# A change to a kernel

A Trainium2 kernel in raw Bass. Each change is traced through the code before it is run; then its result is given, and at the end why.

## The inputs

From the reference program:

~~~python
D_MODEL = 1024
BATCH = 1
SEQ = 256
DEPTH = 2
N_A_LAYERS = DEPTH // 2
N_B_LAYERS = DEPTH - N_A_LAYERS
N_DENSE_LAYERS = (DEPTH + 1) // 2
N_MOE_LAYERS = DEPTH // 2
HGRN_EXPAND = 128
HGRN_HEADS = D_MODEL // HGRN_EXPAND
HGRN_DK = HGRN_EXPAND
HGRN_DV = D_MODEL // HGRN_HEADS
HGRN_CHUNK = 64
SWA_HEAD_DIM = 64
SWA_Q_HEADS = D_MODEL // SWA_HEAD_DIM
SWA_KV_HEADS = 4
SWA_GROUP = SWA_Q_HEADS // SWA_KV_HEADS
WINDOW = 128
REL_BUCKETS = 32
REL_MAX_DIST = 128
D_FF_DENSE = 2816
N_EXPERTS = 8
TOP_K = 2
D_FF_EXPERT = 3584
MOE_BLOCK = 256
NORM_EPS = 1e-6
kernel_name = 'hybrid_hgrn2_swa_yoco_moe'
_drawn_inputs = setup_inputs
def setup_inputs(seed: int = 0) -> dict:
    key = jax.random.key(seed)
    ks = jax.random.split(key, 24)
    D = D_MODEL
    f32 = jnp.float32
    def w(k, shape, fan_in):
        return jax.random.normal(k, shape, f32) * (fan_in ** -0.5)
    def gain(k, shape):
        return 1.0 + 0.05 * jax.random.normal(k, shape, f32)
    q_width = SWA_Q_HEADS * SWA_HEAD_DIM
    kv_width = 2 * SWA_KV_HEADS * SWA_HEAD_DIM
    return {
        'x': jax.random.normal(ks[0], (BATCH, SEQ, D), f32),
        'hgrn_w_in': w(ks[1], (N_A_LAYERS, D, 4 * D), D),
        'hgrn_lb': 0.1 * jax.random.normal(ks[2], (DEPTH + 1, D), f32),
        'hgrn_gnorm': gain(ks[3], (N_A_LAYERS, HGRN_DV)),
        'hgrn_w_out': w(ks[4], (N_A_LAYERS, D, D), D),
        'swa_w_q': w(ks[5], (N_B_LAYERS, D, q_width), D),
        'swa_q_gain': gain(ks[6], (N_B_LAYERS, SWA_HEAD_DIM)),
        'swa_sink': jax.random.normal(ks[7], (N_B_LAYERS, SWA_Q_HEADS), f32),
        'swa_w_o': w(ks[8], (N_B_LAYERS, q_width, D), q_width),
        'kv_norm': gain(ks[9], (D,)),
        'kv_w': w(ks[10], (D, kv_width), D),
        'k_gain': gain(ks[11], (SWA_HEAD_DIM,)),
        'rel_bias': 0.5 * jax.random.normal(ks[12], (REL_BUCKETS, SWA_Q_HEADS), f32),
        'attn_norm': gain(ks[13], (DEPTH, D)),
        'ffn_norm': gain(ks[14], (DEPTH, D)),
        'ffn_w_gate': w(ks[15], (N_DENSE_LAYERS, D, D_FF_DENSE), D),
        'ffn_w_up': w(ks[16], (N_DENSE_LAYERS, D, D_FF_DENSE), D),
        'ffn_w_down': w(ks[17], (N_DENSE_LAYERS, D_FF_DENSE, D), D_FF_DENSE),
        'moe_router': w(ks[18], (N_MOE_LAYERS, D, N_EXPERTS), D),
        'moe_w_gate': w(ks[19], (N_MOE_LAYERS, N_EXPERTS, D, D_FF_EXPERT), D),
        'moe_w_up': w(ks[20], (N_MOE_LAYERS, N_EXPERTS, D, D_FF_EXPERT), D),
        'moe_w_down': w(ks[21], (N_MOE_LAYERS, N_EXPERTS, D_FF_EXPERT, D), D_FF_EXPERT),
    }
def setup_inputs(seed=0):
    import zlib
    import numpy as np
    out = dict(_drawn_inputs(seed))
    spreads = {}
    factors = {}
    for name, (base, spread) in spreads.items():
        noise = np.random.default_rng([zlib.crc32(name.encode()), seed]).standard_normal(out[name].shape)
        drawn = base * np.exp(spread * noise) if base else spread * noise
        out[name] = jnp.asarray(drawn.astype(out[name].dtype))
    for name, factor in factors.items():
        out[name] = (out[name] * factor).astype(out[name].dtype)
    return out
~~~

## The kernel

This version passes the check below. Parts that the changes do not touch are left out, as marked.

~~~python
import math
import itertools
from contextlib import ExitStack
import numpy as np
import concourse.bass as bass
from concourse import mybir
P = 128
D = 1024
KT = D // P
T = 256
TT = T // P
HEADS, HD = 8, 128
CH = 64
NCH = T // CH
QH, KVH, AD = 16, 4, 64
GRP = QH // KVH
WIN = 128
BUCKETS, MAX_DIST = 32, 128
# ... lines 19 to 25 stand in the diff
RAW, SPLIT = 6, 3
LEAD = 2
N_IN, N_OUT, N_FF, N_DOWN, N_K, N_Q, N_V, N_O = 16, 4, 2 * FF // 256, FF // 256, 1, 4, 1, 4
C_OUT = N_IN
C_FF = C_OUT + N_OUT
C_DOWN = C_FF + N_FF
# ... lines 32 to 34 left out
C_O = C_V + N_V
C_MOE = C_O + N_O
CAP, GRPS, GTOK = 96, 3, 32
SUPERS = ((0, 384), (1536, 512))
N_UP, N_DN = 4 * KT, FE // 256
N_LOADS = N_UP + N_DN
LOAD_SIZES = [4 * SUPERS[i // (2 * KT)][1] for i in range(N_UP)] + [2 * D] * N_DN
LOAD_ENDS = list(itertools.accumulate(LOAD_SIZES))
RING = LOAD_ENDS[-1] // 3
# ... lines 44 to 46 left out
for _sup in range(2):
    for _half in range(2):
        _done = PHASE_END[-1] if PHASE_END else 0
        _step = 2 if _half and FAST[_sup] else 1
        UP_USED += [_done + kt // _step + 1 for kt in range(KT)]
        PHASE_END.append(_done + KT // _step)
UP_STEPS = PHASE_END[-1]
PAIRS = KT // 2
# ... lines 55 to 65 left out
MAX_ITEMS = 13
# ... lines 67 to 93 left out
def build_program(nc, a, out):
    f32, f32r = mybir.dt.float32, mybir.dt.float32r
    i32, u32 = mybir.dt.int32, mybir.dt.uint32
    ALU, ACT, AX = mybir.AluOpType, mybir.ActivationFunctionType, mybir.AxisListType
    MUL, ADD, SUB = ALU.mult, ALU.add, ALU.subtract
# ... lines 99 to 116 left out
    def up_source(e, i):
        sup, half, kt = i // (2 * KT), i // KT % 2, i % KT
        at, n = SUPERS[sup]
# ... lines 120 to 127 left out
    ctx = ExitStack()
    with ctx:
        def sb(stack, name, shape, dt=f32):
            return stack.enter_context(nc.sbuf_tensor(name, shape, dt))
# ... lines 132 to 135 left out
        with ExitStack() as over:
            sums = sb(over, "sums", [P, 4, 4 * 256])
        ht_hi = sb(ctx, "ht_hi", [P, KT, T], f32r)
        ht_lo = sb(ctx, "ht_lo", [P, KT, T], f32r)
        xs = sb(ctx, "xs", [P, TT, D])
# ... lines 141 to 143 left out
        with ExitStack() as over:
            up_part = sb(over, "up_part", [P, 2, 256])
            xsum = sb(over, "xsum", [P, 4, PAIRS, GTOK])
        gain_row = sb(ctx, "gain_row", [P, D])
# ... lines 148 to 150 left out
        sink = sb(ctx, "sink", [P, QH])
        rel = sb(ctx, "rel", [BUCKETS, QH])
        router = sb(ctx, "router", [P, KT, E])
        bias_row = sb(ctx, "bias_row", [QH, 3 * P])
        tok_sum = sb(ctx, "tok_sum", [P, 4, TT])
        tok_rstd = sb(ctx, "tok_rstd", [P, 4, TT])
        rstd_row = sb(ctx, "rstd_row", [P, T])
# ... lines 158 to 161 left out
        rstd = sb(ctx, "rstd", [P, 32])
        lb = sb(ctx, "lb", [P, 8, 8])
        items = sb(ctx, "items", [1, 32], i32)
        end_base = sb(ctx, "end_base", [P, 1])
        end_pos = sb(ctx, "end_pos", [P, TT, 2])
# ... lines 167 to 175 stand in the diff
        gT = sb(s, "gT", [P, HEADS, T])
        eT = sb(s, "eT", [P, HEADS, T])
        q_from = [sb(s, f"q_from{j}", [P, HEADS, NCH - 1 - j, CH]) for j in range(NCH - 1)]
        val = sb(s, "val", [P, TT, D])
        og = sb(s, "og", [P, TT, D])
# ... lines 181 to 184 left out
        s.close()
        s = ExitStack()
        mid_hi = sb(s, "mid_hi", [P, FF // P, T], f32r)
        mid_lo = sb(s, "mid_lo", [P, FF // P, T], f32r)
        ff_silu = sb(s, "ff_silu", [P, 2, 512])
        ff_hid = sb(s, "ff_hid", [P, 2, 512])
# ... lines 191 to 199 stand in the diff
        kv_hi = sb(kvs, "kv_hi", [P, KT, T], f32r)
        kv_lo = sb(kvs, "kv_lo", [P, KT, T], f32r)
        kvs.close()
        pairs = ExitStack()
        prs.append(sb(pairs, "pr1", [P, 12, P]))
        pTs.append(sb(pairs, "pT1", [P, 12, P]))
        pairs.close()
        over_kv = sb(s, "over_kv", [P, 2 * KT * T])
        kk = pTs[0][:, 0:4, :].rearrange("p (t k) c -> p t (k c)", t=TT)
        ksq = prs[0][:, 0:4, :].rearrange("p (t k) c -> p t (k c)", t=TT)
        k2 = prs[0][:, 4:12, :].rearrange("p (t g) (i e) -> p t g i e", t=TT, i=2)
        mx = sb(s, "mx", [P, KVH, TT, GRP])
        negm = sb(s, "negm", [P, KVH, TT, GRP])
# ... lines 213 to 226 stand in the diff
        pos = sb(ctx, "pos", [P, TT, 2])
# ... lines 228 to 258 stand in the diff
        hi_ready = sem("hi_ready")
        split_ready = sem("split_ready")
        chunk_used = sem("chunk_used")
        tile_done = sem("tile_done")
        params_loaded = sem("params_loaded")
        router_loaded = sem("router_loaded")
        consts_loaded = sem("consts_loaded")
        x_loaded = [sem(f"x_loaded{t}") for t in range(TT)]
        stats_ready = sem("stats_ready")
        act_own = sem("act_own")
        dve_own = sem("dve_own")
        pool_own = sem("pool_own")
        turned = sem("turned")
# ... lines 272 to 282 left out
        h_part = sem("h_part")
# ... lines 284 to 321 left out
        logits_full = sem("logits_full")
# ... lines 323 to 339 left out
        first_sel = sem("first_sel")
# ... lines 341 to 347 left out
        hidT_ready = sem("hidT_ready")
# ... lines 349 to 368 left out
        pool_pace = sem("pool_pace")
# ... lines 370 to 373 left out
        def split_view(buf, c, width):
            return buf[:, c % SPLIT, :].rearrange("p (k c) -> p k c", c=width)
        def ring_place(k):
            at, size, first = ring_offset(k), LOAD_SIZES[k], (RAW - C_MOE % RAW) * CW
            flat = raw[:, :, :].rearrange("p r c -> p (r c)")
            if at < first:
                assert at + size <= first
                at += C_MOE % RAW * CW
            elif at < RAW * CW:
                assert at + size <= RAW * CW
                at -= first
            else:
                flat, at = more_ring, at - RAW * CW
            return flat[:, at:at + size]
        LOGIT_BANKS = ([banks[2], banks[3], banks[0]], [banks[4], banks[5], banks[1]])
# ... lines 389 to 394 stand in the diff
        FRESH_2 = {(0, 0): banks[6], (0, 1): banks[7], (1, 0): banks[4], (1, 1): banks[5]}
        LO_FFN, LO_KV, LO_Q = 4, 8, 12
        END_BANKS = [banks[3], banks[4], banks[5], banks[6]]
        early = [xs[:, :, :], early_second[:, :, :]]
        PLACES = {"P1": (3, 0, True), "P2": (3, 1, False), "P3": (4, 0, True), "H1": (5, 0, True), "H2": (5, 1, False),
                  "P5": (4, 1, False), "P7": (6, 0, True), "P6": (6, 1, False), "P4": (7, 0, True)}
# ... lines 401 to 403 left out
        TURN0 = TURN_ATT
# ... lines 405 to 409 left out
        def normal_rows(t, c):
            quarter = lambda row: row.rearrange("p (m c i) -> p m c i", c=4, i=GTOK)[:, :, c, :]
            return nc.vector.scalar_tensor_tensor(out=xs[:, t, 256 * c:256 * c + 256].rearrange("p (m i) -> p m i", i=GTOK),
# ... lines 413 to 415 left out
        def _(sp):
            for t in range(TT):
                sp.dma_start(h[:, t, :], a["x"][0][P * t:P * t + P, :]).then_inc(x_loaded[t], 16)
            loads = [
                (const[:, K_HOT:K_END], a["shape_constants"][:, K_HOT:K_END]),
                (rel[:, :], a["rel_bias"]),
                (gain_row[:, :], a["ffn_norm"][1:2, :].to_broadcast([P, D])),
# ... lines 423 to 427 left out
            for c, src in enumerate(stream):
                if c == 4:
                    for param, values in loads:
                        sp.dma_start(param, values).then_inc(params_loaded, 16)
                if c == C_FF + 4:
                    sp.dma_start(router[:, :, :], a["moe_router"][0].rearrange("(k p) e -> p k e", p=P)).then_inc(router_loaded, 16)
                if c >= RAW:
                    sp.wait_ge(split_ready, c - RAW + 1)
                dst = raw[:, c % RAW, :].rearrange("p (k c) -> p k c", k=src.shape[1])
                if c == 0:
                    sp.dma_start(dst[:, 0:4, :], src[:, 0:4, :]).then_inc(first_full, 16)
                    sp.dma_start(dst[:, 4:8, :], src[:, 4:8, :]).then_inc(raw_full[0], 16)
                else:
                    sp.dma_start(dst, src).then_inc(raw_full[c % RAW], 16)
            def load(e, k):
                if k < N_UP:
                    sp.dma_start(ring_place(k), up_source(e, k)).then_inc(load_full[k % SIGNALS], 16)
                else:
                    dst = ring_place(k).rearrange("p (k c) -> p k c", k=2)
                    sp.dma_start(dst, down_source(e, k - N_UP)).then_inc(load_full[k % SIGNALS], 16)
            def wait_used(n, k):
                m = overwritten(k)
                if m >= 0:
                    assert m < N_UP
                    sp.wait_ge(up_used, n * UP_STEPS + UP_USED[m])
                else:
                    assert m + N_LOADS >= N_UP
                    sp.wait_ge(dn_used, n * N_DN + (m + 1))
                sp.sem_inc(sp_pace, 1)
            in_raw = sum(end <= RAW * CW for end in LOAD_ENDS)
            first_lap = sum(end <= RING for end in LOAD_ENDS)
# ... lines 459 to 467 stand in the diff
            def load_rows(n):
                sp.dma_start(xr[:, :, :], x_rows[bass.ds(n * 4 * CAP, 4 * CAP), :].rearrange("(j p) d -> p j d", p=P)).then_inc(xr_loaded, 16)
            for t in range(TT):
                for i in range(2):
                    sp.wait_ge(spread[t][i], 16 * 4)
# ... lines 473 to 476 left out
            sp.wait_ge(routed, 1)
            n_items = sp.value_load(items[0:1, 16:17], min_val=E, max_val=MAX_ITEMS)
            with sp.Fori(1, n_items) as n:
                e = sp.value_load(items[0:1, bass.ds(n, 1)], min_val=0, max_val=E - 1)
# ... lines 481 to 483 left out
                sp.wait_ge(x_ready, n + GRPS)
                sp.sem_inc(sp_pace, 1)
# ... lines 486 to 489 left out
            for t in range(TT):
                for half in range(2):
                    cut = slice(512 * half, 512 * half + 512)
                    sp.wait_ge(combined, 2 * t + half + 1)
                    sp.dma_start(out[0][P * t:P * t + P, cut], h[:, t, cut]).then_inc(stored, 16)
            sp.wait_ge(stored, 16 * TT * 2)
        @block.gpsimd
        def _(pool):
            own = [0]
            def then(ins):
                own[0] += 1
                ins.then_inc(pool_own, 1)
                pool.wait_ge(pool_own, own[0])
# ... lines 503 to 518 left out
            for t in range(TT):
                if t == 1:
                    for half in range(2):
                        pool.wait_ge(h_part, H_MOE + 2 + half + 1)
                        cut = slice(512 * half, 512 * half + 512)
                        by_block = lambda row: row.rearrange("p (m c i) -> p m c i", c=4, i=GTOK)
                        nc.gpsimd.tensor_tensor(xs[:, 1, :].rearrange("p (c m i) -> p m c i", c=4, i=GTOK)[:, 4 * half:4 * half + 4],
# ... lines 526 to 528 left out
                then(nc.gpsimd.tensor_scalar(mine, tok_sum[:, 3, t:t + 1], 1.0 / D, EPS, MUL, ADD))
                nc.gpsimd.tensor_tensor(mine, mine, minus_half[:, 0:1], ALU.pow).then_inc(rstd_ready, 1)
            pool.wait_ge(chunk_used, C_MOE)
# ... lines 532 to 534 left out
            for t in range(TT):
                for i in range(2):
                    for c in range(4):
                        pool.wait_ge(up_used, UP_USED[8 * t + 4 * i + c])
                        pool.sem_inc(pool_pace, 1)
                        to = bass.IndirectOffsetOnAxis(ap=slot[:, t, i, c:c + 1], axis=0)
                        nc.gpsimd.indirect_dma_start(out=x_rows, out_offset=to, in_=xs[:, t, 256 * c:256 * c + 256],
                                                     in_offset=None).then_inc(spread[t][i], 16)
            pool.wait_ge(routed, 1)
            n_before = pool.value_load(items[0:1, 17:18], min_val=E - 1, max_val=MAX_ITEMS - 1)
            pool.wait_ge(early_ready, 1)
            pool.wait_ge(y_stored, n_before * 16)
            pool.sem_inc(pool_pace, 1)
            for t in range(TT):
# ... lines 549 to 554 stand in the diff
                    rows = early[i][:, t, :]
                    then(nc.gpsimd.tensor_scalar(rows, rows, gate[:, t, i:i + 1], None, MUL))
                    if i:
                        pool.wait_ge(early_added, t + 1)
                    nc.gpsimd.tensor_tensor(h[:, t, :], h[:, t, :], rows, ADD).then_inc(early_added, 1)
        @block.scalar
        def _(act):
# ... lines 562 to 564 left out
            def then(ins):
                own[0] += 1
                ins.then_inc(act_own, 1)
                act.wait_ge(act_own, own[0])
            def round_chunk(c, slot_raw, raw_count, slot):
                act.wait_ge(raw_full[slot_raw], raw_count)
                if not (isinstance(c, int) and c < SPLIT):
                    act.wait_ge(chunk_used, c - (SPLIT - 1))
                nc.scalar.activation(w_hi[:, slot, :], raw[:, slot_raw, :], ACT.Copy).then_inc(hi_ready, 1)
            def round_to(c_last):
                while nxt[0] <= c_last:
                    c = nxt[0]
                    round_chunk(c, c % RAW, 16 * (c // RAW + 1), c % SPLIT)
                    nxt[0] += 1
            def head_roots(at, n, width, count):
                act.wait_ge(ssq_ready, count)
                nc.scalar.activation(rstd[:, at:at + n], ssq[:, at:at + n], ACT.Sqrt, bias=eps[:, :], scale=1.0 / width).then_inc(root_ready, 1)
            def norm_stats(i, tiles=range(TT)):
# ... lines 583 to 589 stand in the diff
                act.wait_ge(fresh_turned, turned_at + 2 * t + half + 1)
                for k in range(4):
                    kt = 4 * half + k
                    ins = nc.scalar.activation(hi[:, kt, P * t:P * t + P], FRESH_2[group][:, P * k:P * k + P], ACT.Copy,
                                               scale=cols[:, gain_at + kt:gain_at + kt + 1])
                ins.then_inc(fresh_hi, 1)
            def turn_split(hi, u):
                act.wait_ge(turned, ta[0] + 1)
# ... lines 598 to 612 left out
            def round_x(pairs):
                for u in pairs:
                    act.wait_ge(fresh_turned, u + 1)
                    for k in range(2):
                        kt = 2 * u + k
                        ins = nc.scalar.activation(ht_hi[:, kt, :], FRESH_1[u][:, T * k:T * k + T], ACT.Copy,
# ... lines 619 to 624 left out
            nc.scalar.activation(half_chunk(w_hi, 0), half_chunk(raw, 0), ACT.Copy).then_inc(first_hi, 1)
            round_x((2, 3))
            act.wait_ge(raw_full[0], 16)
            nc.scalar.activation(half_chunk(w_hi, 1), half_chunk(raw, 1), ACT.Copy).then_inc(hi_ready, 1)
# ... lines 629 to 636 left out
            for c in range(N_IN):
                round_to(c + LEAD)
                if c >= 8:
                    act.wait_ge(chunk_used, c + 1)
# ... lines 641 to 669 left out
            act.dma_start(slot_rows.rearrange("(n p) d -> p n d", p=P),
                          a["shape_constants"][:, K_ZERO:K_ZERO + D].unsqueeze(1).to_broadcast([P, blocks, D])).then_inc(rows_zeroed, 16)
# ... lines 672 to 719 left out
            act.wait_ge(chunk_used, C_KV + 1)
# ... lines 721 to 729 left out
            def query_roots(half):
                for t in range(TT):
                    if t == 0:
                        act.wait_ge(tile_done, half + 1)
                    else:
                        act.wait_ge(chunk_used, C_Q + 2 * half + 2)
# ... lines 736 to 744 left out
            def att_round(g):
                use = ta[0] + 4 * g + 3
                act.wait_ge(turned, use + 1)
                nc.scalar.activation(ht_hi[:, 2 * g:2 * g + 2, :],
                                     turn[use % 2][:, :].rearrange("p (k t) -> p k t", k=2), ACT.Copy).then_inc(turn_hi, 1)
            for g in range(KVH):
# ... lines 751 to 763 left out
                if g == 0:
                    act.wait_ge(chunk_used, C_V + 1)
# ... lines 766 to 786 left out
            nc.scalar.activation(xs[:, 1, :], xs[:, 1, :], ACT.Copy, scale=tok_rstd[:, 3, 1:2]).then_inc(hn_ready[1], 1)
# ... lines 788 to 793 left out
            with act.Fori(0, n_items) as n:
                for sup, (_, w) in enumerate(SUPERS):
                    act.wait_ge(up_used, n * UP_STEPS + PHASE_END[2 * sup])
                    if sup:
                        act.wait_ge(e_hid_ready, n * (2 * GRPS) + GRPS)
                    for j in range(GRPS):
                        nc.scalar.activation(e_silu[:, j, 0:w], banks[j][:, 0:w], ACT.Silu).then_inc(e_silu_ready, 1)
# ... lines 801 to 806 left out
                nc.scalar.activation(yb[GTOK:2 * GTOK, 768:1024], banks[1][CAP:P, 256:512], ACT.Copy).then_inc(yb_ready, 1)
                act.wait_ge(yb_ready, n * 2 + 3)
                act.sem_inc(act_pace, 1)
                act.dma_start(slot_rows[bass.ds(n * CAP, CAP), :], yb[:, :]).then_inc(y_stored, 16)
                act.wait_ge(y_stored, n * 16 + 16)
                act.sem_inc(act_pace, 1)
        @block.vector
        def _(dve):
# ... lines 815 to 817 left out
            def then(ins):
                own[0] += 1
                ins.then_inc(dve_own, 1)
                dve.wait_ge(dve_own, own[0])
            def rest_chunk(c, slot_raw, slot):
                dve.wait_ge(hi_ready, c + 1)
                nc.vector.tensor_tensor(w_lo[:, slot, :], raw[:, slot_raw, :], plain(w_hi[:, slot, :]), SUB).then_inc(split_ready, 1)
# ... lines 825 to 838 left out
            def copy_row(i):
                dve.wait_ge(row_full, i + 1)
                nc.vector.tensor_copy(rstd_row[:, :], banks[5][:, 0:T]).then_inc(row_ready, 1)
# ... lines 842 to 848 left out
            def turn_copy(dst, part=None):
                dve.wait_ge(turned, td[0] + 1)
# ... lines 851 to 855 left out
            def add_part(c, done, group, bank, scale):
                t, half = group
                if group == (1, 1):
                    dve.wait_ge(chunk_used, c + 1)
# ... lines 860 to 862 left out
                if scale is None:
                    nc.vector.tensor_tensor(part, part, bank[:, :], ADD).then_inc(h_part, 1)
                else:
                    nc.vector.scalar_tensor_tensor(out=part, in0=bank[:, :], scalar=scale, in1=part, op0=MUL, op1=ADD).then_inc(h_part, 1)
# ... lines 867 to 883 left out
            nc.vector.tensor_tensor(half_chunk(w_lo, 0), half_chunk(raw, 0), plain(half_chunk(w_hi, 0)), SUB).then_inc(first_lo, 1)
            rest_x((2, 3))
            dve.wait_ge(hi_ready, 1)
            nc.vector.tensor_tensor(half_chunk(w_lo, 1), half_chunk(raw, 1), plain(half_chunk(w_hi, 1)), SUB).then_inc(split_ready, 1)
# ... lines 888 to 904 left out
            def mask_scores(hd):
                dve.wait_ge(turned, td[0] + 1)
# ... lines 907 to 912 left out
            def scale_features(c):
                dst = fT if c < 4 else qT
                i = c % 4
                dve.wait_ge(chunk_used, c + 1)
                nc.vector.tensor_tensor(dst[:, 2 * i:2 * i + 2, :], proj_bank(c)[:, :].rearrange("p (k t) -> p k t", k=2),
                                        rstd_row[:, :].unsqueeze(1).to_broadcast([P, 2, T]), MUL).then_inc(feat_free, 1)
            for c in range(N_IN):
# ... lines 920 to 925 left out
                if c == 2:
                    dve.wait_ge(turned, td[0] + 1)
# ... lines 928 to 1035 left out
            for b in range(FF // 256):
# ... lines 1037 to 1047 left out
                dve.wait_ge(chunk_used, g + 1)
                nc.vector.tensor_tensor(ff_silu[:, b % 2, :].rearrange("p (k t) -> p k t", k=2),
                                        banks[2 * (b % 2)][:, :].rearrange("p (k t) -> p k t", k=2),
                                        rstd_row[:, :].unsqueeze(1).to_broadcast([P, 2, T]), MUL).then_inc(gate_scaled, 1)
# ... lines 1052 to 1057 left out
                dve.wait_ge(chunk_used, g + 2)
# ... lines 1059 to 1083 left out
            nc.vector.tensor_reduce(ssq[:, 0:TT * KVH], heads(ksq[:, :, :].rearrange("p t c -> p (t c)")), AX.X, ADD).then_inc(ssq_ready, 1)
# ... lines 1085 to 1087 left out
            for i in range(2):
                nc.vector.tensor_tensor(k2[:, :, :, i, :].rearrange("p t g e -> p (t g) e"), heads(kflat),
                                        kgain[:, :].unsqueeze(1).to_broadcast([P, TT * KVH, AD]), MUL).then_inc(keys_ready, 1)
            rest_to(C_Q + 3)
            def query_sums(half):
                for t in range(TT):
                    dve.wait_ge(sq_ready, 4 + TT * half + t + 1)
                    at = QH * half + 8 * t
                    nc.vector.tensor_reduce(ssq[:, at:at + 8], heads(xs[:, t, 512 * half:512 * half + 512]), AX.X, ADD).then_inc(ssq_ready, 1)
            def query_norms(half):
# ... lines 1098 to 1100 left out
                for t in range(TT):
                    at = QH * half + 8 * t
# ... lines 1103 to 1115 left out
            def largest(g):
                l = LOGIT_BANKS[g % 2]
                for i in (1, 0):
                    dve.wait_ge(logits_full, 3 * g + 2 - i)
                    then(nc.vector.reduce_max(mx[:, g, 1, i:GRP:2], l[1 + i][:, :].rearrange("p (h k) -> p h k", h=2), axis=AX.X))
                dve.wait_ge(logits_full, 3 * g + 3)
# ... lines 1122 to 1147 left out
            for g in range(KVH):
                if g == KVH - 1:
# ... lines 1150 to 1152 left out
                if g + 1 < KVH:
                    normalise(g + 1)
                if g + 2 < KVH:
                    largest(g + 2)
                if g == KVH - 1:
                    rest_to(C_O + 3)
                att_rest(g)
            rest_to(C_MOE - 1)
            add = lambda t, half: add_part(C_MOE - 1, 6, (t, half), OUT_BANKS[t][half], None)
            add(0, 0)
# ... lines 1163 to 1169 stand in the diff
            then(nc.vector.tensor_scalar(late[:, :], iota8, -1.0, float(E - 1), MUL, ADD))
            add(1, 0)
            dve.wait_ge(rstd_ready, 4)
            for c in range(4):
                ins = normal_rows(0, c)
# ... lines 1175 to 1177 left out
            nc.vector.tensor_copy(hnT[:, 4:8, P:T], RAW_TURN[1, 1][:, :].rearrange("p (k t) -> p k t", k=4)).then_inc(rows_turned_dve, 1)
            def choose(t):
                dve.wait_ge(logit_full, t + 1)
                then(nc.vector.max(out=top[:, t, :], in_=LOGITS[t]))
                then(nc.vector.max_index(out=topi[:, t, :], in_max=top[:, t, :], in_values=LOGITS[t]))
                then(nc.vector.tensor_copy(topf[:, t, :], topi[:, t, 0:2]))
                then(nc.vector.tensor_tensor(hot[:, t, :, :], iota8.unsqueeze(1).to_broadcast([P, 2, E]),
                                             topf[:, t, :].unsqueeze(2).to_broadcast([P, 2, E]), ALU.is_equal))
                nc.vector.tensor_tensor(mask[:, t, :], hot[:, t, 0, :], hot[:, t, 1, :], ADD).then_inc(mask_ready, 1)
            def first_rows(t):
                dve.wait_ge(mask_ready, t + 1)
                dve.wait_ge(rank_full, t + 1)
                then(nc.vector.tensor_copy(rank0[:, t, :], RANKS[t]))
                nc.vector.tensor_scalar(sel[:, t, :], const[:, K_IOTA:K_IOTA + CAP], rank0[:, t, 0:1], mask[:, t, 0:1],
                                        ALU.is_equal, MUL).then_inc(first_sel, 1)
            choose(0)
            first_rows(0)
            choose(1)
            first_rows(1)
            dve.wait_ge(rank_full, 3)
# ... lines 1198 to 1205 stand in the diff
            for j in range(GRPS):
                dve.wait_ge(gathered, j + 1)
                nc.vector.transpose(xT[:, j, :, :].rearrange("p k t -> p (k t)"), banks[GRPS + j][:, 0:256]).then_inc(x_ready, 1)
            def token_sums(done):
                a11, a12, a21, a22 = (xT[:, j, k:KT:2, :] for j in range(2) for k in range(2))
# ... lines 1211 to 1217 left out
            dve.wait_ge(x_ready, GRPS)
            token_sums(0)
            every_choice = lambda ap: ap.rearrange("p t i -> p (t i)").unsqueeze(2)
            nc.vector.tensor_scalar(big[:, :, :], rank0[:, :, :], float(CAP), float(CAP), ALU.is_ge, MUL)
            then(nc.vector.tensor_tensor(rank[:, :, :], rank0[:, :, :], base[:, :].unsqueeze(1).to_broadcast([P, TT, E]), ADD))
            dve.wait_ge(rstd_ready, 3 + TT)
            then(nc.vector.tensor_tensor(gate[:, :, 0:1], top[:, :, 1:2], top[:, :, 0:1], SUB))
            nc.vector.tensor_tensor(gate[:, :, 1:2], gate[:, :, 0:1], tok_rstd[:, 3, :].unsqueeze(2), MUL).then_inc(gap_ready, 1)
            then(nc.vector.tensor_tensor(late[:, :], late[:, :], which[:, 0:E], ADD))
            then(nc.vector.tensor_tensor(big[:, :, :], big[:, :, :], late[:, :].unsqueeze(1).to_broadcast([P, TT, E]), MUL))
            then(nc.vector.tensor_tensor(rank[:, :, :], rank[:, :, :], big[:, :, :], ADD))
            then(nc.vector.tensor_tensor(hot[:, :, :, :], hot[:, :, :, :], rank[:, :, :].unsqueeze(2).to_broadcast([P, TT, 2, E]), MUL))
            then(nc.vector.tensor_reduce(pos[:, :, :].rearrange("p t i -> p (t i)"), hot[:, :, :, :].rearrange("p t i e -> p (t i) e"), AX.X, ADD))
            row8 = const[0:1, K_IOTA:K_IOTA + 8]
            along = lambda v: v.unsqueeze(1).to_broadcast([1, 8, 2, E])
            nc.vector.tensor_copy(itf[0:1, 0:8], row8)
            nc.vector.tensor_scalar(nth[:, 0, :], which[0:1, 0:E], 0.0, None, ADD)
            nc.vector.tensor_scalar(nth[:, 1, :], which[0:1, 0:E], 1.0, None, ADD)
            then(nc.vector.tensor_tensor(whose[:, :, :], more[0:1, :, :], row8.unsqueeze(1).to_broadcast([1, 2, E]), MUL))
# ... lines 1237 to 1250 left out
            nc.vector.tensor_tensor(slot[:, :, :, :].rearrange("p t i c -> p (t i) c"), every_choice(block_of[:, :, :]).to_broadcast([P, 2 * TT, 4]),
                                    quarters[:, :].unsqueeze(1).to_broadcast([P, 2 * TT, 4]), ADD).then_inc(slots_ready, 1)
# ... lines 1253 to 1266 left out
            def weight_sums(n, sup, pair):
# ... lines 1268 to 1274 left out
                def free(nth):
                    if pair:
                        dve.wait_ge(sum_used, n * (T_STEPS // 4 * 3) + (done // 4 * 3 - 3 + nth))
# ... lines 1278 to 1288 left out
            def up_columns(n, sup):
# ... lines 1290 to 1297 left out
                nc.vector.tensor_tensor(e_hid[:, 0, lo], s1, piece("P2", b), ADD).then_inc(part_ready, 1)
# ... lines 1299 to 1305 left out
                nc.vector.tensor_tensor(e_hid[:, 1, hi], s2, piece("P5", b), ADD).then_inc(part_ready, 1)
                dve.wait_ge(e_silu_ready, n * (2 * GRPS) + (GRPS * sup + GRPS))
                nc.vector.tensor_tensor(e_hid[:, 2, 0:w], e_silu[:, 2, 0:w], banks[PLACES["H1"][0]][:, 0:w], MUL).then_inc(e_hid_ready, 1)
                dve.wait_ge(part_ready, n * per_item + (done + 5))
                for j in range(2):
                    nc.vector.tensor_tensor(e_hid[:, j, 0:w], e_hid[:, j, 0:w], e_silu[:, j, 0:w], MUL).then_inc(e_hid_ready, 1)
            n_items = dve.value_load(items[0:1, 16:17], min_val=E, max_val=MAX_ITEMS)
            with dve.Fori(0, n_items) as n:
                for sup, (_, w) in enumerate(SUPERS):
# ... lines 1315 to 1318 left out
                    else:
                        dve.wait_ge(up_used, n * UP_STEPS + PHASE_END[2 * sup + 1])
                        for j in range(GRPS):
                            dve.wait_ge(e_silu_ready, n * (2 * GRPS) + (GRPS * sup + j + 1))
                            nc.vector.tensor_tensor(e_hid[:, j, 0:w], e_silu[:, j, 0:w], banks[GRPS + j][:, 0:w], MUL).then_inc(e_hid_ready, 1)
                    dve.wait_ge(e_hid_ready, n * (2 * GRPS) + (GRPS * sup + GRPS))
                    for j in range(GRPS):
                        nc.vector.transpose(hidT[sup][:, j, :, :].rearrange("p (m k) t -> p m k t", k=2),
                                            e_hid[:, j, 0:w].rearrange("p (m i k) -> p m k i", k=2, i=GTOK)).then_inc(hidT_ready, 1)
                    dve.wait_ge(hidT_ready, n * (2 * GRPS) + (GRPS * sup + GRPS))
# ... lines 1329 to 1331 left out
                dve.wait_ge(x_ready, n + (GRPS + 1))
# ... lines 1333 to 1335 left out
                nc.vector.tensor_copy(yb[2 * GTOK:CAP, 768:1024], banks[2][CAP:P, 0:256]).then_inc(yb_ready, 1)
            dve.wait_ge(end_turned, 1)
            nc.vector.tensor_copy(end_selT[:, :], banks[0][0:CAP, 0:T]).then_inc(end_sel_ready, 1)
# ... lines 1339 to 1345 left out
        def _(pe):
# ... lines 1347 to 1358 left out
            def turn_rows(rows, quarters=range(4)):
                for u in quarters:
# ... lines 1361 to 1366 left out
                    ins.then_inc(turned, 1)
            def turn_fresh(t, half, at):
                pe.wait_ge(h_part, at + 2 * t + half + 1)
# ... lines 1370 to 1383 left out
            def to_features(c, bank, hi, lo, fresh=None):
# ... lines 1385 to 1393 left out
                ins.then_inc(chunk_used, 1)
            def to_rows(c, width, kts, k0, n_k, hi, lo, dst, since=None, tell=False, fresh=None, then_turn=None):
# ... lines 1396 to 1417 left out
                ins.then_inc(chunk_used, 1)
# ... lines 1419 to 1426 left out
            nc.tensor.transpose(turn_bank()[:, 0:16], bias_row[:, 0:P], const[0:16, K_ID:K_ID + 16]).then_inc(turned, 1)
# ... lines 1428 to 1435 left out
            nc.tensor.transpose(turn_bank()[:, 0:48], vecs[:, :], const[0:48, K_ID:K_ID + 48]).then_inc(turned, 1)
            for _ in range(11):
                nc.tensor.matmul(banks[0][:, 0:P], eT[:, 0, 0:P], eT[:, 0, 0:P], start=True, stop=True)
            def first_features(bank):
# ... lines 1440 to 1453 left out
                ins.then_inc(chunk_used, 1)
# ... lines 1455 to 1468 left out
            for c in range(14):
                project(c)
                if c == 1:
# ... lines 1472 to 1474 left out
                    nc.tensor.matmul(turn_bank()[0:QH, 0:3 * P], rel[:, :], const[0:BUCKETS, K_HOT:K_HOT + 3 * P],
                                     start=True, stop=True).then_inc(turned, 1)
            pe.wait_ge(hgrn_ready, 1)
            def scores(hd):
# ... lines 1479 to 1490 left out
                whole(CH, P, P, key(3), qT[:, hd, P:T]).then_inc(turned, 1)
            def readout(hd):
                pe.wait_ge(turn_free, score_use[hd])
                at = HD * (hd % 2)
# ... lines 1495 to 1562 left out
            def turn_queries(half):
                for t in range(TT):
# ... lines 1565 to 1568 left out
                    ins.then_inc(turned, 1)
# ... lines 1570 to 1575 left out
            for t in range(TT):
# ... lines 1577 to 1579 left out
                ins.then_inc(turned, 1)
            turn_queries(0)
            queries(N_Q - 1)
            def logits(g):
# ... lines 1584 to 1591 left out
                def one_head(t, hh, told, by):
                    head, seen = GRP * g + hh, P * (t + 1)
                    rows = slice(AD * (hh % 2), AD * (hh % 2) + AD)
                    bank, at = (0, P * hh) if t == 0 else (1 + hh % 2, 2 * P * (hh // 2))
# ... lines 1596 to 1608 left out
            def turn_probs(g):
                for u in range(3):
# ... lines 1611 to 1614 left out
                    ins.then_inc(turned, 1)
                return tp[0]
            def attend(g, turned_by):
# ... lines 1618 to 1620 left out
                for hh in range(GRP):
                    row, at = AD * (hh % 2), 256 * (hh // 2)
# ... lines 1623 to 1627 left out
                ins.then_inc(turned, 1)
# ... lines 1629 to 1637 left out
            for g in range(KVH):
# ... lines 1639 to 1645 left out
                if g == KVH - 2:
                    pe.wait_ge(exps_ready, KVH)
                    project_out(0)
            assert tp[0] == TURN_ATT
            def finish_out(t, q):
                tok, cut = slice(P * t, P * t + P), slice(512 * q, 512 * q + 512)
                for i in (2, 3):
# ... lines 1653 to 1660 left out
                    if (t, q) == (1, 1):
                        ins.then_inc(chunk_used, 1)
                if (t, q) != (1, 1):
                    ins.then_inc(part_done, 1)
            def turn_raw(t, half):
                pe.wait_ge(h_part, H_MOE + 2 * t + half + 1)
# ... lines 1667 to 1693 left out
            nc.tensor.matmul(RANKS[0], before, mask[:, 0, :], start=True, stop=True).then_inc(rank_full, 1)
# ... lines 1695 to 1707 left out
            nc.tensor.matmul(RANKS[1], before, mask[:, 1, :], start=False, stop=True).then_inc(rank_full, 1)
            nc.tensor.matmul(COUNTS, every, mask[:, 1, :], start=False, stop=True).then_inc(rank_full, 1)
# ... lines 1710 to 1771 left out
            with nc.Fori(0, n_items, engines=bass.OrderedEngineSet([pe.engine]), hint_back_edge=True,
# ... lines 1773 to 1775 left out
                pe.wait_ge(x_ready, n + GRPS)
                for sup, (_, w) in enumerate(SUPERS):
                    i = 2 * KT * sup
                    if sup:
                        pe.wait_ge(e_silu_ready, n * (2 * GRPS) + GRPS)
# ... lines 1781 to 1792 left out
                    if sup:
                        pe.wait_ge(e_hid_ready, n * (2 * GRPS) + GRPS)
# ... lines 1795 to 1804 left out
                for i in range(N_DN):
                    if i == 0:
                        pe.wait_ge(e_silu_ready, n * (2 * GRPS) + 2 * GRPS)
                        pe.wait_ge(hidT_ready, n * (2 * GRPS) + GRPS)
                    if i == SUPERS[1][0] // (2 * P):
                        pe.wait_ge(hidT_ready, n * (2 * GRPS) + 2 * GRPS)
# ... lines 1811 to 1836 left out
~~~

## The check

Each version is built for the chip and then run in the instruction-level simulator with its race detector on. The run must end, and the outputs must be finite and agree with the reference within bounds. A version can fail by a data race, a semaphore race, a deadlock, NaN or inf, wrong values, a read of memory that it has not written, or a refusal by the build. The simulator fills memory that was never written with NaN and refuses most reads of bytes that still belong to an earlier tile.

## Change 1, to the kernel above

~~~diff
--- before.py
+++ after.py
@@ -19,7 +19,8 @@
 FF = 2816
 E, FE = 8, 3584
 FKT = FE // P
-LOOP_SLOT = 128
+LOOP_SLOT = 0
+LOW = 16240
 EPS = 1e-6
 MASKED = -1e30
 CW = 2048
@@ -167,9 +168,10 @@
         in_end = sb(ctx, "in_end", [P, TT, 2])
         away = sb(ctx, "away", [P, TT, 2])
         early_slot = sb(ctx, "early_slot", [P, TT, 2], u32)
-        dense = ExitStack()
-        w_hi = sb(dense, "w_hi", [P, SPLIT, CW], f32r)
-        w_lo = sb(dense, "w_lo", [P, SPLIT, CW], f32r)
+        with ExitStack() as over:
+            sb(over, "low", [P, LOW])
+            w_hi = sb(over, "w_hi", [P, SPLIT, CW], f32r)
+            w_lo = sb(over, "w_lo", [P, SPLIT, CW], f32r)
         s = ExitStack()
         fT = sb(s, "fT", [P, HEADS, T])
         qT = sb(s, "qT", [P, HEADS, T])
@@ -191,9 +193,9 @@
         s.close()
         s = ExitStack()
         bias_rev = sb(s, "bias_rev", [P, QH, 2 * P])
-        vt = sb(s, "vt", [P, TT, 256])
         kT = sb(s, "kT", [P, KVH, T])
         aqT = sb(s, "aqT", [P, QH // 2, T])
+        vt = sb(s, "vt", [P, TT, 256])
         prs = [sb(s, "pr0", [P, 12, P])]
         pTs = [sb(s, "pT0", [P, 12, P])]
         kvs = ExitStack()
@@ -213,14 +215,37 @@
         sinkd = sb(s, "sinkd", [P, KVH, TT, GRP])
         rsum = sb(s, "rsum", [P, KVH, TT, GRP])
         s.close()
-        dense.close()
+        with ExitStack() as over:
+            sb(over, "below_lo", [P, LOW + SPLIT * CW])
+            hnT = sb(over, "hnT", [P, KT, T])
+            rank0 = sb(over, "rank0", [P, TT, E])
+            top = sb(over, "top", [P, TT, 8])
+            topi = sb(over, "topi", [P, TT, 8], u32)
+            topf = sb(over, "topf", [P, TT, 2])
+            hot = sb(over, "hot", [P, TT, 2, E])
+            mask = sb(over, "mask", [P, TT, E])
+            rank = sb(over, "rank", [P, TT, E])
+            big = sb(over, "big", [P, TT, E])
+            more = sb(over, "more", [P, 2, E])
+            which = sb(over, "which", [P, E + 1])
+            nth = sb(over, "nth", [1, 2, E])
+            whose = sb(over, "whose", [1, 2, E])
+            it = sb(over, "it", [1, 8, 2, E])
+            itf = sb(over, "itf", [1, 32])
         more_ring = sb(ctx, "more_ring", [P, RING - RAW * CW])
+        ones = sb(ctx, "ones", [P, E + 1])
+        base = sb(ctx, "base", [P, E])
+        late = sb(ctx, "late", [P, E])
+        over_cap = sb(ctx, "over_cap", [P, E + 1])
+        steps = sb(ctx, "steps", [P, 44])
+        quarters = sb(ctx, "quarters", [P, 4])
+        with ExitStack() as over:
+            squares = sb(over, "squares", [P, D])
+        early_second = sb(ctx, "early_second", [P, TT, D])
         xT = sb(ctx, "xT", [P, GRPS, KT, GTOK])
         sel = sb(ctx, "sel", [P, TT, CAP])
         xr = sb(ctx, "xr", [P, GRPS, D // 4])
         slot = sb(ctx, "slot", [P, TT, 2, 4], u32)
-        steps = sb(ctx, "steps", [P, 44])
-        quarters = sb(ctx, "quarters", [P, 4])
         passed = sb(ctx, "passed", [P, TT, 2, 44])
         block_of = sb(ctx, "block_of", [P, TT, 2])
         yb = sb(ctx, "yb", [CAP, D])
@@ -228,31 +253,9 @@
         gate = sb(ctx, "gate", [P, TT, 2])
         end_sel = sb(ctx, "end_sel", [P, TT, 2, CAP])
         end_selT = sb(ctx, "end_selT", [CAP, T])
-        s = ExitStack()
-        early_second = sb(ctx, "early_second", [P, TT, D])
-        e_silu = sb(s, "e_silu", [P, GRPS, 512])
-        e_hid = sb(s, "e_hid", [P, GRPS, 512])
-        hidT = [sb(s, f"hidT{i}", [P, GRPS, n // GTOK, GTOK]) for i, (at, n) in enumerate(SUPERS)]
-        s.close()
-        hnT = sb(ctx, "hnT", [P, KT, T])
-        rank0 = sb(ctx, "rank0", [P, TT, E])
-        top = sb(ctx, "top", [P, TT, 8])
-        topi = sb(ctx, "topi", [P, TT, 8], u32)
-        topf = sb(ctx, "topf", [P, TT, 2])
-        hot = sb(ctx, "hot", [P, TT, 2, E])
-        mask = sb(ctx, "mask", [P, TT, E])
-        rank = sb(ctx, "rank", [P, TT, E])
-        big = sb(ctx, "big", [P, TT, E])
-        more = sb(ctx, "more", [P, 2, E])
-        over = sb(ctx, "over", [P, E + 1])
-        which = sb(ctx, "which", [P, E + 1])
-        ones = sb(ctx, "ones", [P, E + 1])
-        base = sb(ctx, "base", [P, E])
-        late = sb(ctx, "late", [P, E])
-        nth = sb(ctx, "nth", [1, 2, E])
-        whose = sb(ctx, "whose", [1, 2, E])
-        it = sb(ctx, "it", [1, 8, 2, E])
-        itf = sb(ctx, "itf", [1, 32])
+        e_silu = sb(ctx, "e_silu", [P, GRPS, 512])
+        e_hid = sb(ctx, "e_hid", [P, GRPS, 512])
+        hidT = [sb(ctx, f"hidT{i}", [P, GRPS, n // GTOK, GTOK]) for i, (at, n) in enumerate(SUPERS)]
         banks = [ctx.enter_context(nc.psum_tensor(f"bank{i}", [P, 512], f32)) for i in range(8)]
         turn = banks[6:8]
         raw_full = [sem(f"raw_full{i}") for i in range(RAW)]
@@ -389,6 +392,7 @@
         PAIR_BANKS = [banks[0], banks[1], banks[4], banks[5]]
         HGRN_OUT = [[banks[2], banks[3]], [banks[0], banks[1]]]
         OUT_BANKS = [[banks[2], banks[3]], [banks[0], banks[4]]]
+        KEYS_END = QH * 2 * P + KVH * T + QH // 2 * T
         TURN_ATT = 3 + HEADS + 4 + TT + 4 + 4 * KVH
         GROUPS = ((0, 0), (0, 1), (1, 0), (1, 1))
         FRESH_1 = [banks[4], banks[5], banks[2], banks[3]]
@@ -459,9 +463,11 @@
             for k in range(in_raw):
                 sp.wait_ge(split_ready, C_MOE - RAW + (LOAD_ENDS[k] - 1) // CW + 1)
                 load(0, k)
-            sp.wait_ge(chunk_used, C_MOE)
-            sp.wait_ge(h_part, 3 * 4)
             for k in range(in_raw, N_UP):
+                if k == in_raw:
+                    sp.wait_ge(logits_full, 3 * KVH)
+                if k < first_lap and LOAD_ENDS[k - 1] <= RAW * CW + KEYS_END < LOAD_ENDS[k]:
+                    sp.wait_ge(turned, TURN_ATT)
                 if k >= first_lap:
                     wait_used(0, k)
                 load(0, k)
@@ -549,6 +555,8 @@
                 for i in range(2):
                     at = bass.IndirectOffsetOnAxis(ap=early_slot[:, t, i:i + 1], axis=0)
                     nc.gpsimd.indirect_dma_start(out=early[i][:, t, :], out_offset=None, in_=slot_rows, in_offset=at).then_inc(fetched[t][i], 16)
+            pool.wait_ge(hidT_ready, n_before * (2 * GRPS) + 2 * GRPS)
+            pool.sem_inc(pool_pace, 1)
             for i in range(2):
                 for t in range(TT):
                     pool.wait_ge(fetched[t][i], 16)
@@ -583,7 +591,7 @@
                 for t in tiles:
                     if i:
                         act.wait_ge(h_part, 4 * (i - 1) + 2 * t + 2)
-                    spare = hidT[1][:, 0:2, :, :].rearrange("p g m t -> p (g m t)") if i == 3 else xs[:, t, :]
+                    spare = squares[:, :] if i == 3 else xs[:, t, :]
                     nc.scalar.activation(spare, h[:, t, :], ACT.Square, accum_out=tok_sum[:, i, t:t + 1]).then_inc(stats_ready, 1)
             def fresh_round(hi, gain_at, turned_at, group):
                 t, half = group
@@ -1163,7 +1171,7 @@
             add(0, 1)
             iota8 = const[:, K_IOTA:K_IOTA + E]
             nc.vector.memset(ones[:, :], 1.0)
-            nc.vector.memset(over[:, :], 0.0)
+            nc.vector.memset(over_cap[:, :], 0.0)
             nc.vector.tensor_scalar(base[:, :], iota8, float(CAP), None, MUL)
             nc.vector.tensor_scalar(steps[:, :], const[:, K_IOTA:K_IOTA + 44], float(GTOK), float(GTOK), MUL, ADD)
             nc.vector.tensor_scalar(quarters[:, :], const[:, K_IOTA:K_IOTA + 4], float(GTOK), None, MUL)
@@ -1198,8 +1206,8 @@
             for i in range(2):
                 ins = nc.vector.tensor_scalar(more[:, i, :], COUNTS, float(CAP * (i + 1)), None, ALU.is_gt)
             then(ins)
-            then(nc.vector.tensor_tensor(over[:, 1:E + 1], more[:, 0, :], more[:, 1, :], ADD))
-            then(nc.vector.tensor_tensor_scan(which[:, :], ones[:, :], over[:, :], 0.0, MUL, ADD))
+            then(nc.vector.tensor_tensor(over_cap[:, 1:E + 1], more[:, 0, :], more[:, 1, :], ADD))
+            then(nc.vector.tensor_tensor_scan(which[:, :], ones[:, :], over_cap[:, :], 0.0, MUL, ADD))
             nc.vector.tensor_scalar(itf[0:1, 16:17], which[0:1, E:E + 1], float(E), None, ADD)
             then(nc.vector.tensor_scalar(itf[0:1, 17:18], which[0:1, E:E + 1], float(E - 1), None, ADD))
             nc.vector.tensor_copy(items[0:1, 16:18], itf[0:1, 16:18]).then_inc(counted, 1)
~~~

### Trace

1. The hunks in order.
- `LOOP_SLOT` goes from 128 to 0; `LOW = 16240` is new.
- `w_hi`, `w_lo` move above a `low` filler, and the `dense` stack goes.
- `vt` moves behind `aqT`.
- `hnT` and the routing buffers move to `below_lo`, onto `w_lo`. `ones, base, late, over_cap, steps, quarters, squares, early_second` follow `more_ring`.
- `e_silu`, `e_hid`, `hidT` become plain `ctx` buffers.
- `KEYS_END` is new. SP drops `chunk_used >= C_MOE` and `h_part >= 12`, and takes `logits_full >= 3 * KVH` and `turned >= TURN_ATT`.
- Pool gains a wait on `hidT_ready`; `spare` becomes `squares`; `over` becomes `over_cap`.

2. The map, in floats per partition from the base B after `early_slot`. `w_hi` is 16240..22384, with slots at 16240, 18288 and 20336. `w_lo` is 22384..28528, with slots at 22384, 24432 and 26480.
`LOAD_ENDS[-1]` is 16·1536 + 16·2048 + 14·2048 = 86016, so `RING` is 28672 and `more_ring` is 16384 long: B..16384. It covers `low` and the first 144 floats of `w_hi` slot 0.
Small buffers run 16384..16466, `squares` to 17490, `early_second` to 18514, `xT` to 19282, `sel` to 19474, `xr` to 20242, `yb` to about 21462, `end_selT` to 22110, `e_silu` to 23646, `e_hid` to 25182, `hidT` to 27870. Padding shifts these slightly. The peak stays at `w_lo`'s end; the old layout put the same 12288 under the phase buffers, so growth is small.

3. Does any phase outgrow `low`? FFN: 5632·2 + 1024·2 = 13312. Attention: 4096 + 1024 + 2048 + 512 + 1536·2 + 4096 + four times 32 = 14976. HGRN prints 15360, with lines 181 to 184 left out, and 880 spare. The HGRN total cannot be formed.

4. Which chunks use which slots at the end? The counts give C_O = 16+4+22+11+1+4+1 = 59 and C_MOE = 63. Chunks 59, 60, 61, 62 use slots 2, 0, 1, 2. `finish_out` runs `for i in (2, 3)`, so it reads chunks 61 and 62 only. Slot 0 therefore belongs last to chunk 60, whose products precede any finished group.

5. SP loads. `in_raw` is 8 (8·1536 = 12288) and `first_lap` is 18. At k=8 SP waits `logits_full >= 12`. Loads 8 to 11 cover 0..6144: `bias_rev` 0..4096, `kT` to 5120, part of `aqT` to 7168. `largest` uses counts 3g+1 to 3g+3, so 12 is the last logits matmul. The Trainium skill says matmuls complete in program order, so `kT` and `aqT` are finished with.
Is `bias_rev` read later by another engine? `largest` takes the maximum directly from the banks after `logits_full`, which fits a bias added by TensorE; lines 1596 to 1608 are left out. No printed later reader exists.

6. The second wait. `KEYS_END` is 4096 + 1024 + 2048 = 7168, and 12288 + 7168 = 19456. `LOAD_ENDS[11]` is 18432 and `LOAD_ENDS[12]` is 19968, so k=12 (6144..7680) is the first to touch `vt` and waits `turned >= 37`. The assertion `tp[0] == TURN_ATT` follows the attention loop, so 37 includes the last `attend`. `vt`, `prs` and `pTs` have no reader after it, and the softmax scratch fed those probabilities earlier. The moved `vt` closes.

7. The last first-lap load, k=17, covers 14336..16384, including 144 floats of `w_hi` slot 0. Does chunk 60's reading precede `turned` 37? The load before it needs `split_ready >= 63`: (12288−1)//2048 + 1 = 6 and C_MOE − 6 + 6 = 63. Rounding chunk 62 required `chunk_used >= 60`, which proves chunk 59 finished, but not 60.
`project_out(0)` stands at the end of trip g=2. Chunk 60's products must lie between there and `finish_out`; lines 1639 to 1645 are left out, so their place relative to `attend(3)` is not printed. Its inputs, group 1's features, exist by trip 3. This is the riskiest access, and no printed line shows a fault.

8. Early DVE writes: `memset(ones)` through `late` come after `add(0, 0)` and `add(0, 1)`. They land at 16384..16466 in `w_hi` slot 0. A finished output group means chunk 60 has been used. `squares` in the same slot is written by ScalarE after `h_part >= 8 + 2t + 2`, later still.

9. `hnT` is exactly `w_lo` slot 0. Its values come from `turn_raw`, which waits `h_part`, and thus from after chunk 60. `rank0` and its neighbours lie in slot 1, owned by chunk 61 until group (1,1). Can `choose(0)` write `top` before that? Before it, DVE copies `RAW_TURN[1, 1]`, which needs the fourth `h_part`; `add_part` for (1,1) has `dve.wait_ge(chunk_used, c + 1)` = 63. Closed. `sel`, `xT`, `xr`, `passed` and `gate` all follow routing.

10. `e_silu` 22110..23646 overwrites only part of `hnT`. ScalarE writes it after `up_used`, which TensorE raises after its router products. `e_hid` overlaps the routing buffers at 24432..about 24800, but DVE itself writes it, after its own routing work and the `dve_own` waits of `then` behind that work. The old layout overlaid `hnT` and routing buffers on these same tensors. `hidT` reaches 27870, over slots last read by chunks 61 and 62; it is written inside the item loop, long after them.

11. Pool: `n_before` is `which[E] + 7` and `n_items` is `which[E] + 8`. The wait is `n_before * 6 + 6`, or `n_items * 6`; DVE increments `hidT_ready` three times for each of two supers, so the last item meets it exactly. With 8 items that is 48. No printed DVE loop line waits for Pool's later additions, so no cycle appears. `early_second` now sits in 16466..18514, clear of `e_hid` and `hidT`; its users come after `y_stored`, long after `squares`.

12. The renames: `over_cap` is memset, filled at `1:E + 1`, and scanned under the same name. It is SBUF on VectorE throughout. `over` survives as a stack name only. `LOOP_SLOT`'s use is left out.

13. Weighing. Every printed overlap has an ordering line, and the freed SP waits are replaced by `logits_full` and `turned`. The riskiest new access is load 17's 144 floats on `w_hi` slot 0. The line relied upon is `sp.wait_ge(turned, TURN_ATT)`, provided chunk 60 is multiplied before the last `attend`. If not, a data race would come first. The forecast is a pass.

Verdict before the run: it passes the check (chance of passing: 73 in 100).

### Result

The version passed the check. It also gave the right result on a Trainium2 chip.

## Why change 1 passed

A near version failed with a data race:

~~~text
RaceCondition: Single-core race (core 0)
WRITE(sel) without proper synchronization with prior op WRITE(squares) which is Activation instruction #254, but this WRITE is only synchronized with Activation instructions through #253.
Prior Instruction I-1331 : ACT Activation wait:S[h_part]>=12 out=[dt.float32@squares_set:[[1024, 128], [1, 1024]], dt.float32@tok_sum_set+7:[[8, 128], [1, 1]]] in=[dt.float32@h_set+1024:[[2048, 128], [1, 1024]], 0, 1, 0] func=ActivationFunctionType.Square  update:S[stats_ready]++1
[cut]
~~~

From that version to this one:

~~~diff
--- before.py
+++ after.py
@@ -242,4 +242,5 @@
         with ExitStack() as over:
             squares = sb(over, "squares", [P, D])
+        early_second = sb(ctx, "early_second", [P, TT, D])
         xT = sb(ctx, "xT", [P, GRPS, KT, GTOK])
         sel = sb(ctx, "sel", [P, TT, CAP])
@@ -253,5 +254,4 @@
         end_sel = sb(ctx, "end_sel", [P, TT, 2, CAP])
         end_selT = sb(ctx, "end_selT", [CAP, T])
-        early_second = sb(ctx, "early_second", [P, TT, D])
         e_silu = sb(ctx, "e_silu", [P, GRPS, 512])
         e_hid = sb(ctx, "e_hid", [P, GRPS, 512])
~~~

`squares` is the buffer where the near version broke. It is scratch whose stack closes at once, so whatever `ctx` allocates next takes its bytes. From the printed shapes that is 16466..17490 in floats past the trace's base, padding aside.

Here the next line is `early_second = sb(ctx, "early_second", [P, TT, D])`, 16466..18514. It absorbs all of `squares` and moves `xT` to 18514 and `sel` to 19282..19474. `early_second` is first written by Pool's fetches, after `pool.wait_ge(y_stored, n_before * 16)`, long after both Squares.

In the near version `early_second` stood after `end_selT`. `xT` then began at 16466 and `sel` at 17234..17426, inside `squares`. The message names WRITE(`sel`) against I-1331, the Square waiting `h_part >= 12` and writing `tok_sum_set+7`, which is i = 3, t = 1. The write was synchronized only through Activation #253, one short of #254.

The `sel` writer is likely `first_rows(0)`: it waits `mask_ready` and `rank_full` for t = 0, and neither printed wait names the second Square. The deciding rule, from code and message: two engines' writes to shared bytes need a wait covering the last earlier write. Here the bytes are disjoint.

The trace in hindsight. The forecast was right. Step 2's map decides it: `sel` at 19282..19474 lies clear of `squares` at 16466..17490, and step 11 orders `early_second` after `y_stored`. The trace never asked whether `sel` could meet `squares`.

Step 9 is false in "`sel`, `xT`, `xr`, `passed` and `gate` all follow routing": `first_rows(0)` writes `sel` before `choose(1)`, so routing is half done. The near run shows a write of `sel` that is not ordered after the second Square. Step 7 is loose in "The load before it needs `split_ready >= 63`": that wait belongs to load k = 7, ten loads before load 17, and reaches it through SP's program order. Step 13 overstates in "Every printed overlap has an ordering line": step 7 itself found no printed line that places chunk 60 before the last `attend`.

Steps 3 (HGRN total), 5 (readers of `bias_rev`), 7 (place of chunk 60) and 9 (the `add` for group (1, 1)) rest on left-out lines. The simulator pass settles those doubts for the checker only; the chip run shows a right result.

To carry over. When a scratch buffer's stack closes at once, identify which tensors the next allocations put on its bytes, and where the scratch is used before them, check that each one's first writer is ordered after the last use of the scratch, for every tile index. Moving one allocation line can change which tensor that is.
